# A change to a kernel

A Trainium2 kernel in raw Bass. Each change is traced through the code before it is run; then its result is given, and at the end why.

## The inputs

From the reference program:

~~~python
D_MODEL = 1024
BATCH = 1
SEQ = 256
DEPTH = 2
N_META = 16
N_EVEN = (DEPTH + 1) // 2
N_ODD = DEPTH // 2
EPS = 1e-5
D_SSD = D_MODEL // 2
SSD_HEADDIM = 64
SSD_HEADS = D_SSD // SSD_HEADDIM
SSD_GROUPS = 2
SSD_STATE = 128
SSD_CONV = 5
SSD_CHUNK = 128
SSD_CONV_DIM = D_SSD + 2 * SSD_GROUPS * SSD_STATE
D_DIFF = D_MODEL // 2
DIFF_HEADDIM = 64
DIFF_HEADS = D_DIFF // (2 * DIFF_HEADDIM)
ROPE_THETA = 500000.0
ROPE_DIM = DIFF_HEADDIM // 4
Q_BLOCK = 128
IN_AB = D_SSD + SSD_CONV_DIM + 2 * SSD_HEADS + 3 * D_DIFF
D_HYENA = D_MODEL
HYENA_SHORT = 3
HYENA_BANDS = 16
HYENA_EMB = 2 * HYENA_BANDS + 1
HYENA_FILTER_WIDTH = 64
HYENA_SHIFT = 0.05
HYENA_TARGET = 1e-2
HYENA_FAST_DECAY = 0.3
HYENA_SLOW_DECAY = 1.5
D_FF = 2816
N_EXPERTS = 8
TOP_K = 2
D_FF_EXPERT = 3584
kernel_name = 'hybrid_ssd_diffattn_hyena_moe_encoder'
F32 = jnp.float32
~~~

The reference program's inputs, by name, type and shape:

~~~text
x: float32 [1, 256, 1024]
meta_tokens: float32 [16, 1024]
norm_mix_even: float32 [1, 1024]
w_in_ab: float32 [1, 1024, 3088]
ssd_conv_w: float32 [1, 5, 1024]
ssd_conv_b: float32 [1, 1024]
ssd_a_log: float32 [1, 2, 8]
ssd_dt_bias: float32 [1, 2, 8]
ssd_d: float32 [1, 2, 8]
ssd_norm_w: float32 [1, 512]
diff_lambda: float32 [1, 4, 64]
diff_subln_w: float32 [1, 128]
w_out_ab: float32 [1, 1024, 1024]
norm_ffn_even: float32 [1, 1024]
ffn_w_gate: float32 [1, 1024, 2816]
ffn_w_up: float32 [1, 1024, 2816]
ffn_w_down: float32 [1, 2816, 1024]
norm_mix_odd: float32 [1, 1024]
hy_w_in: float32 [1, 1024, 3072]
hy_b_in: float32 [1, 3072]
hy_conv_w: float32 [1, 3, 3072]
hy_conv_b: float32 [1, 3072]
hy_f_w1: float32 [1, 33, 64]
hy_f_b1: float32 [1, 64]
hy_f_w2: float32 [1, 64, 64]
hy_f_b2: float32 [1, 64]
hy_f_w3: float32 [1, 64, 64]
hy_f_b3: float32 [1, 64]
hy_f_w4: float32 [1, 64, 2048]
hy_f_freq: float32 [1, 3, 64]
hy_skip: float32 [1, 1024]
hy_w_out: float32 [1, 1024, 1024]
hy_b_out: float32 [1, 1024]
norm_ffn_odd: float32 [1, 1024]
moe_router: float32 [1, 1024, 8]
moe_w_gate: float32 [1, 8, 1024, 3584]
moe_w_up: float32 [1, 8, 1024, 3584]
moe_w_down: float32 [1, 8, 3584, 1024]
final_norm: float32 [1024]
~~~

## The kernel

This version passes the check below. Parts that the changes do not touch are left out, as marked.

~~~python
from contextlib import ExitStack
import math
import numpy as np
import concourse.bass as bass
from concourse import mybir
F32 = mybir.dt.float32
F32R = mybir.dt.float32r
BF16 = mybir.dt.bfloat16
I32 = mybir.dt.int32
ALU = mybir.AluOpType
ACT = mybir.ActivationFunctionType
AX = mybir.AxisListType
P = 128
# ... lines 14 to 16 left out
META = 16
# ... lines 18 to 27 left out
FEXP = 3584
NE = 8
# ... lines 30 to 33 left out
CAP = 128
WIDE = 512
STAGES = FEXP // WIDE
LATER = 2 * SEQ // (CAP + 1)
# ... lines 38 to 42 left out
C_NME, C_CW, C_CB, C_SNW, C_SUB, C_NFE, C_NMO, C_BIN, C_SKIP, C_BOUT, C_A = 0, 8, 48, 56, 60, 61, 69, 77, 101, 109, 117
# ... lines 44 to 48 left out
K_AT = {}
# ... lines 50 to 55 left out
def shape_constants():
    f32 = np.float32
    c = np.zeros((P, K_ALL), f32)
    def put(name, a):
        at, n = K_AT[name]
        c[:a.shape[0], at:at + n] = a.reshape(a.shape[0], n)
# ... lines 62 to 113 left out
class Steps:
    def __init__(self, eng, chain):
        self.eng, self.chain, self.count, self.i, self.per = eng, chain, {}, None, {}
    def __call__(self, ins, sem=None):
        sem = self.chain if sem is None else sem
        ins.then_inc(sem, 1)
        n = self.count[id(sem)] = self.count.get(id(sem), 0) + 1
        self.eng.wait_ge(sem, n if self.i is None or id(sem) not in self.per else self.per[id(sem)] * self.i + n)
# ... lines 122 to 126 left out
    def end(self, times):
# ... lines 128 to 131 left out
def tile_order():
# ... lines 133 to 167 left out
    for h in range(ATT):
        add("at", 3 * h, 3)
# ... lines 170 to 182 left out
    add("down", 0, 8)
# ... lines 184 to 200 left out
ORDER = tile_order()
NUMBER = {key: n for n, key in enumerate(ORDER)}
CREDIT = {"hy": 8, "gate": 4, "up": 4}
def trunk(nc, A, out):
    ctx = ExitStack()
    with ctx:
        sems = {}
        def sem(name):
            if name not in sems:
                sems[name] = ctx.enter_context(nc.semaphore(name))
            return sems[name]
        def sb(name, shape, dt=F32):
            return ctx.enter_context(nc.sbuf_tensor(name, shape, dt))
        ps = [ctx.enter_context(nc.psum_tensor(f"ps{i}", [P, 512], F32)) for i in range(8)]
        bank = [ps[(len(ORDER) + 2 + b) % 8] for b in range(8)]
# ... lines 216 to 240 left out
        def overlay(name, at, *dims):
            with ExitStack() as early:
                if at:
                    early.enter_context(nc.sbuf_tensor(name + "_at", [P, at], F32))
                return early.enter_context(nc.sbuf_tensor(name, [P] + list(dims), F32R))
# ... lines 246 to 249 left out
        with ExitStack() as early:
            raw = early.enter_context(nc.sbuf_tensor("raw", [P, 6, 2048], F32))
        w_lo = sb("w_lo", [P, 6, 2048], F32R)
        w_hi = sb("w_hi", [P, 6, 2048], F32R)
        xg_hi = sb("xg_hi", [P, KT, CAP], F32R)
        xg_lo = sb("xg_lo", [P, KT, CAP], F32R)
        eh_hi = sb("eh_hi", [P, 4, CAP], F32R)
        eh_lo = sb("eh_lo", [P, 4, CAP], F32R)
# ... lines 258 to 261 left out
        esg = sb("esg", [P, WIDE])
        eh = sb("eh", [P, WIDE])
# ... lines 264 to 270 left out
        osb2 = raw[:, 0, :].rearrange("p (t d) -> p t d", t=2)
        def const(name, *dims):
            at, n = K_AT[name]
            a = ktab[:, at:at + n]
# ... lines 275 to 277 left out
        CK, SK, CI, SI, US, WC = const("ck", 2), const("sk", 2), const("ci", 2), const("si", 2), const("us", 2), const("wc", KT)
# ... lines 279 to 281 left out
        def area(at, a, b=None, c=None):
            n = a * (b or 1) * (c or 1)
            assert at + n <= arena_n, (at, n)
            v = arena[:, at:at + n]
# ... lines 286 to 316 left out
        KR = area(0, 2, D)
        KI = area(2048, 2, D)
        kfb = area(6144, 3, 2 * D)
        KE = area(12288, 2, D)
        KO = area(14336, 2, D)
# ... lines 322 to 368 left out
        def last_tile(n):
# ... lines 370 to 376 left out
            if n < B_HY:
                return ("down", (n - B_DN) // 2 * 2 + (n - B_DN) % 2)
# ... lines 379 to 382 left out
        moe = {n: A[n] for n in ("moe_w_gate", "moe_w_up", "moe_w_down")}
        @block.sync
        def _(sp):
            for tt in range(2):
                sp.dma_start(xtok[:, tt, :], A["x"][0, tt * P:(tt + 1) * P, :]).then_inc(sem(f"x{tt}_in"), 16)
            sp.dma_start(prow[C_NME:C_NME + KT, 0, :], A["norm_mix_even"].rearrange("e (t p) -> (e t) p", p=P)).then_inc(sem("nme_in"), 16)
            for n, (src, k) in enumerate(stream[0:2]):
                sp.dma_start(slot(n, k), src).then_inc(slot_in[n % RING], 16)
            rows = [(0, C_CW, A["ssd_conv_w"].rearrange("e k (t p) -> (e k t) p", p=P)),
# ... lines 392 to 404 left out
            for k in range(SHORT):
                rows.append((1, 24 * k, A["hy_conv_w"][0, k:k + 1, D:].rearrange("e (t p) -> (e t) p", p=P)))
                rows.append((1, 24 * k + 16, A["hy_conv_w"][0, k:k + 1, 0:D].rearrange("e (t p) -> (e t) p", p=P)))
            for which, at, src in rows:
                sp.dma_start(prow[at:at + src.shape[0], which, :], src).then_inc(sem("param_in"), 16)
            for k, name in enumerate(("hy_f_b1", "hy_f_b2", "hy_f_b3")):
                sp.dma_start(prow[k:k + 1, 2, 0:64], A[name]).then_inc(sem("param_in"), 16)
            sp.dma_start(prow[3:6, 2, 0:64], A["hy_f_freq"][0]).then_inc(sem("param_in"), 16)
            assert len(rows) + 4 == 24
            for n, (src, k) in enumerate(stream):
                if n < 2:
                    continue
                if n >= RING:
                    sp.wait_ge(sem("tile_ready"), NUMBER[last_tile(n - RING)] + 1)
                if n == B_DN + 4:
                    sp.dma_start(win, A["k_window"]).then_inc(sem("filter_in"), 16)
                    sp.wait_ge(sem("xn2_ready"), KT)
                    sp.dma_start(fw4[0:64, :], A["hy_f_w4"][0]).then_inc(sem("filter_in"), 16)
                sp.dma_start(slot(n, k), src).then_inc(slot_in[n % RING], 16)
            sp.wait_ge(sem("hyena_done"), 1)
            def load_gu(j, S, e, s, wait):
                if wait:
                    sp.wait_ge(sem("gu_used"), 4 * S + (j - 3))
                src = moe[("moe_w_gate", "moe_w_up")[j // 2]][0, bass.ds(e, 1), WIDE * (j % 2):WIDE * (j % 2) + WIDE, WIDE * s:WIDE * s + WIDE]
                dst = raw[:, j, :].rearrange("p (k n) -> p k n", k=4)
                sp.dma_start(dst, src.rearrange("e (k p) n -> p (e k) n", p=P)).then_inc(sem(f"unit_in{j}"), 16)
            def load_d(j, S, e, s, wait):
                if wait:
                    sp.wait_ge(sem("d_used"), 2 * S + (j - 1))
                src = moe["moe_w_down"][0, bass.ds(e, 1), WIDE * s + 256 * j:WIDE * s + 256 * j + 256, :]
                dst = raw[:, 4 + j, :].rearrange("p (k n) -> p k n", k=2)
                sp.dma_start(dst, src.rearrange("e (k p) n -> p (e k) n", p=P)).then_inc(sem(f"unit_in{4 + j}"), 16)
            def item(i, e, before=None):
                first = before is None
                for j in range(4):
                    load_gu(j, STAGES * i, e, 0, not first)
                for j in range(2):
                    if first:
                        load_d(j, 0, e, 0, False)
                    else:
                        load_d(j, STAGES * i - 1, before, STAGES - 1, True)
                for s in range(1, STAGES):
                    for j in range(4):
                        load_gu(j, STAGES * i + s, e, s, True)
                    for j in range(2):
                        if s > 1 or not first:
                            load_d(j, STAGES * i + (s - 1), e, s - 1, s > 1 or not first)
            item(0, 0)
            with sp.Fori(1, NE) as i:
                item(i, i, i - 1)
            sp.wait_ge(sem("later_table"), 1)
            more = sp.value_load(tab[0:1, 0:1], min_val=0, max_val=LATER)
            with sp.If(more > 0):
                with sp.Fori(0, more) as j:
                    before = sp.value_load(tab[0:1, bass.ds(j + 1, 1)], min_val=0, max_val=NE - 1)
                    e = sp.value_load(tab[0:1, bass.ds(j + 2, 1)], min_val=0, max_val=NE - 1)
# ... lines 461 to 467 stand in the diff
                    c = slice(512 * half, 512 * half + 512)
                    sp.dma_start(out[0, tt * P:(tt + 1) * P, c], osb2[:, tt, c]).then_inc(sem("out_done"), 16)
            sp.wait_ge(sem("out_done"), 64)
        @block.gpsimd
        def _(pool):
            g = Steps(pool, sem("pool_chain"))
            g(nc.gpsimd.memset(ones[:], 1.0), sem("pool_consts"))
            g(nc.gpsimd.memset(eps[:], EPS), sem("pool_consts"))
            g(nc.gpsimd.memset(xsum, 1.0), sem("pool_consts"))
            g(nc.gpsimd.memset(ind[:], 0.0))
            g(nc.gpsimd.memset(ind[:, 3:4], 1.0), sem("pool_consts"))
            pool.wait_ge(sem("table_in"), 32)
            for h in range(HEADS):
                pool.wait_ge(sem("dt_ready"), 1)
                if h >= 2:
                    pool.wait_ge(sem("m_ready"), h - 1)
                for tt, (t0, n) in enumerate(TOKS):
                    g(nc.gpsimd.tensor_scalar(W1[0:n, h % 2, tt, :], UB[0:n, tt, :], dtw[0:n, 4, 16 * tt + 8 + h:16 * tt + 9 + h],
                                              None, ALU.mult), sem("w1_ready"))
                for j in ((), (), (0,), (1,), (2,), (3,), (4,), (5, 6, 7))[h]:
                    pool.wait_ge(used("proj"), 13 + j)
                    g(nc.gpsimd.tensor_tensor(by_cos[:, j, :], qk[:, j, :], cosT, ALU.mult), sem("by_cos"))
            for lt in range(2):
                pool.wait_ge(sem("kt_scaled"), lt + 1)
                g(nc.gpsimd.tensor_tensor(KO[:, lt, :], kfb[:, lt, 0:D], kfb[:, lt, D:2 * D], ALU.subtract), sem("ko_ready"))
            g(nc.gpsimd.memset(late, 0.0))
            pool.wait_ge(sem("coef_ready"), 1)
            pool.wait_ge(sem("v_ready"), 1)
            for m in range(1, META + 1):
                c = slice(META - m, META)
                v_m = hyc[:, 8:16, META - m:META - m + 1].to_broadcast([P, KT, m])
                g(nc.gpsimd.tensor_tensor(latep[:, :, 0:m], coefn[:, :, 0:m], v_m, ALU.mult))
                g(nc.gpsimd.tensor_tensor(late[:, :, c], late[:, :, c], latep[:, :, 0:m], ALU.add), sem("late_ready") if m == META else None)
            for k in range(4):
                half, ft = k // 2, k % 2
                c = slice(512 * half, 512 * half + 512)
                pool.wait_ge(sem("prod_ready"), 4 * k + 4)
                g(nc.gpsimd.tensor_tensor(YR[:, ft, c], prod[:, 0, :], prod[:, 1, :], ALU.subtract), sem("spec_ready"))
                g(nc.gpsimd.tensor_tensor(YI[:, ft, c], prod[:, 2, :], prod[:, 3, :], ALU.add), sem("spec_ready"))
        @block.scalar
        def _(act):
# ... lines 509 to 511 left out
            def copy(group, k, dst, part=P, cols=slice(0, T), scale=1.0):
                t = ready(act, group, k)
                a(nc.scalar.activation(dst, t[0:part, cols], ACT.Copy, scale=scale), used(group))
# ... lines 515 to 521 left out
            def turned_in(k):
                t = ready(act, "xin", k)
                if k < 4:
                    tt, half = k // 2, k % 2
                    a(nc.scalar.activation(hT[:, 4 * half:4 * half + 4, META + P * tt:META + P * tt + P],
                                           t[:, :].rearrange("p (a b) -> p a b", a=4), ACT.Copy), used("xin"))
                else:
                    a(nc.scalar.activation(hT[:, :, 0:META], t[:, 0:P].rearrange("p (a b) -> p a b", a=8), ACT.Copy), used("xin"))
# ... lines 530 to 543 left out
            def parameters():
                t = ready(act, "param", 0)
                a(nc.scalar.activation(par[:, C_CW:C_A], t[:, C_CW:C_A], ACT.Copy))
                a(nc.scalar.activation(par[:, C_HCW:C_B], t[:, C_HCW:C_B], ACT.Copy))
                a(nc.scalar.activation(par[0:64, C_FV:C_FV + 6], t[0:64, C_FV:C_FV + 6], ACT.Copy), used("param"))
# ... lines 549 to 589 left out
            a(nc.scalar.activation(dtw[:, 6, 0:32], t[:, 0:32], ACT.Copy))
            a(nc.scalar.activation(dtw[0:META, 6, 32:48], t[0:META, 32:48], ACT.Copy), used("cs"))
# ... lines 592 to 596 left out
            def decay_rows(h):
                for way, dst in ((0, M[:, h % 4]), (1, RB[:, h % 2])):
# ... lines 599 to 601 left out
                    for tt, (t0, n) in enumerate(TOKS):
                        a(nc.scalar.activation(dst[0:n, tt, :], t[0:n, 0:T], ACT.Relu, scale=-1.0,
# ... lines 604 to 637 left out
            def turned_map(h):
                for kt, (k0, n) in enumerate(TOKS):
                    copy("at", 3 * h + kt, aT[0:n, h % 2, kt, :], n)
# ... lines 641 to 668 left out
            def ring_high(n, i=0, k=KT):
                act.wait_ge(slot_in[n % RING], 16 * (n // RING + 1) + 16 * i)
                nc.scalar.activation((ring_hi if n < B_HY else ring_hi2)[:, n % 2, 0:256 * k], ring[:, n % RING, 0:256 * k], ACT.Copy).then_inc(sem("ring_high"), 1)
# ... lines 672 to 682 left out
            def norm_high(first):
                for k in range(KT):
                    act.wait_ge(sem("xn_plain"), first + k + 1)
                    nc.scalar.activation(xn_hi[:, k, :], xn[:, k, :], ACT.Copy).then_inc(sem("xn_high"), 1)
# ... lines 687 to 696 left out
            with act.Fori(0, 5) as i:
# ... lines 698 to 700 left out
                a.end(5)
# ... lines 702 to 706 left out
            for d in range(8):
                if d % 2 == 0:
                    act.wait_ge(sem("half_done"), d // 2 + 1)
                else:
                    act.wait_ge(sem("tile_ready"), NUMBER[("down", d)] + 1)
                if d < 6:
                    ring_high(B_DN + d + 2, 0, 11)
                if d % 2:
                    squares("down", "squares3", d - 1)
                    squares("down", "squares3", d)
# ... lines 717 to 723 left out
            for k in range(8):
                ft, half = k // 4, k % 2
                dst = KR if k % 4 < 2 else KI
                copy("kspec", k, dst[:, ft, 512 * half:512 * half + 512], P, slice(0, 512))
# ... lines 728 to 732 left out
            def first_tap(i, b):
# ... lines 734 to 737 left out
                if isinstance(i, int):
                    column, o = (lambda at: par[:, at + j:at + j + 1]), hyc[:, j, :]
                else:
                    column, o = (lambda at: par[:, bass.ds(j + at, 1)]), hyc[:, bass.ds(j, 1), :].rearrange("p a t -> p (a t)")
                a(nc.scalar.activation(pad[:, b, 1:1 + T], ps[n % 8][:, 0:T], ACT.Identity, bias=column(C_BIN)), used("hy"))
                a(nc.scalar.activation(o, pad[:, b, 0:T], ACT.Identity, bias=column(C_HCB), scale=column(C_HCW)), sem("tap0_ready"))
            with act.Fori(0, 2) as i:
# ... lines 745 to 749 left out
                a.end(2)
# ... lines 751 to 758 left out
            def high_gu(j, S):
                act.wait_ge(sem(f"unit_in{j}"), 16 * S + 16)
                nc.scalar.activation(w_hi[:, j, :], raw[:, j, :], ACT.Copy).then_inc(sem("gu_high"), 1)
            def high_d(j, S):
                act.wait_ge(sem(f"unit_in{4 + j}"), 16 * S + 16)
                nc.scalar.activation(w_hi[:, 4 + j, :], raw[:, 4 + j, :], ACT.Copy).then_inc(sem("d_high"), 1)
# ... lines 765 to 778 left out
            def silu(S):
                act.wait_ge(sem("gu_used"), 4 * S + 2)
                nc.scalar.activation(esg[:], bank[0][:, :], ACT.Silu).then_inc(sem("sg_ready"), 1)
            def turned_high(S):
                act.wait_ge(sem("turned"), S + 1)
                nc.scalar.activation(eh_hi[:].rearrange("p a b -> p (a b)"), bank[2][:, :], ACT.Copy).then_inc(sem("eh_high"), 1)
            def gathered_high(i):
                for half in range(2):
                    act.wait_ge(sem("gather_ready"), 2 * i + half + 1)
                    nc.scalar.activation(xg_hi[:, 4 * half:4 * half + 4, :].rearrange("p a b -> p (a b)"), bank[6 + half][:, :],
                                         ACT.Copy).then_inc(sem("xg_high"), 1)
            def result_high(n):
                act.wait_ge(sem("d_used"), 2 * STAGES * n)
                for half in range(2):
                    c = slice(512 * half, 512 * half + 512)
                    nc.scalar.activation(ye_hi[:, c], bank[4 + half][:, :], ACT.Identity, scale=gslot[:, 0:1]).then_inc(sem("ye_high"), 1)
            def scatter_table(i):
                act.wait_ge(sem("sel_turned"), i + 1)
                nc.scalar.activation(SELT[:], bank[3][:, 0:SEQ], ACT.Copy).then_inc(sem("selt_ready"), 1)
                nc.scalar.activation(gslot[:], bank[3][:, SEQ:SEQ + 1], ACT.Copy).then_inc(sem("gslot_ready"), 1)
            def item(i, first=False):
                S = STAGES * i
                if not first:
                    high_gu(0, S)
                    high_gu(1, S)
                gathered_high(i)
                if not first:
                    high_gu(2, S)
                    high_gu(3, S)
                for s in range(STAGES):
                    if s == 1 and not first:
                        act.wait_ge(sem("gslot_ready"), i)
                        result_high(i)
                    if s == 4:
                        scatter_table(i)
                    if s or not first:
                        high_d(0, S + (s - 1))
                        turned_high(S + (s - 1))
                        high_d(1, S + (s - 1))
                    silu(S + s)
                    if s < STAGES - 1:
                        for j in range(4):
                            high_gu(j, S + (s + 1))
            item(0, True)
            with act.Fori(1, NE) as i:
                item(i)
            act.wait_ge(sem("later_table"), 1)
            more = act.value_load(tab[0:1, 0:1], min_val=0, max_val=LATER)
            with act.If(more > 0):
# ... lines 828 to 836 stand in the diff
            for c in range(4):
                act.wait_ge(sem("comb_used"), 4 * more + (4 * NE - 3 + c))
                k = slice(2 * c, 2 * c + 2)
                nc.scalar.activation(sq[:, k, 0:SEQ], hT[:, k, META:T], ACT.Square).then_inc(sem("final_squares"), 1)
            for tt in range(2):
                act.wait_ge(sem("final_ss"), tt + 1)
                nc.scalar.activation(rstd[:, tt:tt + 1], bank[tt][:, 0:1], ACT.Sqrt, bias=eps[:, 0:1], scale=1.0 / D).then_inc(sem("final_root"), 1)
            act.wait_ge(sem("final_rstd"), 1)
            for tt in range(2):
                act.wait_ge(sem("final_turn"), 3 + tt)
                nc.scalar.activation(osb2[:, tt, 512:1024], bank[4 + tt][:, :], ACT.Identity, scale=rstd[:, tt:tt + 1]).then_inc(sem("out_ready_act"), 1)
        @block.vector
        def _(dve):
            v = Steps(dve, sem("dve_chain"))
            V = nc.vector
            def mult_add(out_, in0, scalar, in1, s=None, op0=ALU.mult, op1=ALU.add):
                v(V.scalar_tensor_tensor(out=out_, in0=in0, scalar=scalar, in1=in1, op0=op0, op1=op1), s)
            def norm(group, col, toks=slice(0, T), s=None, weights=par):
                n = toks.stop - toks.start
                dve.wait_ge(used(group), 1)
                v(V.reciprocal(rstd[:, 0:n], rstd[:, 0:n]))
                for k in range(KT):
                    mult_add(xn[:, k, 0:n], hT[:, k, toks], par[:, col + k:col + k + 1], rstd[:, 0:n], s, ALU.mult, ALU.mult)
            def square(lo, hi, s, toks=slice(0, T)):
                v(V.tensor_tensor(sq[:, lo:hi, toks], hT[:, lo:hi, toks], hT[:, lo:hi, toks], ALU.mult), s)
            v(V.memset(xp, 0.0))
            V.memset(crd[:, 0:1], 0.0).then_inc(used("up"), CREDIT["up"])
            V.memset(crd[:, 1:2], 0.0).then_inc(sem("taps_ready"), 8)
            v(V.memset(dtw, 0.0))
            row_squares = sq[:].rearrange("p k t -> p (k t)")[:, D:2 * D]
            dve.wait_ge(sem("pool_consts"), 4)
            dve.wait_ge(sem("x1_in"), 16)
            v(V.tensor_tensor(row_squares, xtok[:, 1, :], xtok[:, 1, :], ALU.mult))
            v(V.tensor_reduce(xsum[:, 1:2], row_squares, AX.X, ALU.add), sem("x1_sum"))
            t = ready(dve, "nme", 0)
            v(V.tensor_copy(par[:, C_NME:C_NME + KT], t[:, 0:KT]), used("nme"))
            dve.wait_ge(sem("x_root"), 1)
# ... lines 874 to 910 left out
            def filter_argument(k):
# ... lines 912 to 915 left out
                v(V.tensor_scalar(x1, x1, ROUND, None, ALU.subtract))
# ... lines 917 to 959 left out
            v(V.tensor_tensor(lam[:, 4:5], lam[:, 3:4], lam[:, 2:3], ALU.subtract))
# ... lines 961 to 964 left out
            def combine(item, k, dst, exps):
# ... lines 966 to 971 left out
                mult_add(dst, pk[:, 1, :], stat[:, k1, 3:4], pk[:, 0, :], sem("a_ready"))
# ... lines 973 to 986 left out
            def softmaxes(h):
                if h >= 2:
                    dve.wait_ge(used("at"), 3 * (h - 1))
# ... lines 990 to 1016 left out
            def ring_low(n, i=0, k=KT):
# ... lines 1018 to 1020 left out
                V.tensor_tensor(ring_lo[:, n % RING, c], ring[:, n % RING, c], high.bitcast(F32), ALU.subtract).then_inc(sem("ring_split"), 1)
# ... lines 1022 to 1024 left out
            def split_norm(col, s):
                for k in range(KT + 1):
# ... lines 1027 to 1029 left out
                    if k >= 1:
                        dve.wait_ge(sem("xn_high"), KT + k)
                        V.tensor_tensor(xn_lo[:, k - 1, :], xn[:, k - 1, :], xn_hi[:, k - 1, :].bitcast(F32), ALU.subtract).then_inc(sem(s), 1)
            def weighted_low(k, col):
                dve.wait_ge(sem("xn_high"), k + 1)
                V.scalar_tensor_tensor(out=xn_lo[:, k, :], in0=hT[:, k, :], scalar=par[:, col + k:col + k + 1], in1=xn_hi[:, k, :].bitcast(F32),
                                       op0=ALU.mult, op1=ALU.subtract).then_inc(sem("xn2_ready"), 1)
# ... lines 1037 to 1055 left out
            def up(i, b):
# ... lines 1057 to 1060 left out
                hi, lo = (a[:, 4 * i + b, :] if isinstance(i, int) else a[:, bass.ds(4 * i + b, 1), :].rearrange("p a t -> p (a t)")
# ... lines 1062 to 1064 left out
                v(V.tensor_tensor(lo, h, hi.bitcast(F32), ALU.subtract), sem("ffh_ready"))
# ... lines 1066 to 1072 left out
            with dve.Fori(0, 5) as i:
# ... lines 1074 to 1076 left out
                v.end(5)
# ... lines 1078 to 1083 left out
            for d in range(8):
                if d % 2:
                    for j in (d - 1, d):
                        t = ready(dve, "down", j)
                        v(V.tensor_tensor(ffp[:, j % 2, :], t[:, 0:T], rstd[:], ALU.mult))
                        v(V.tensor_tensor(hT[:, j, :], hT[:, j, :], ffp[:, j % 2, :], ALU.add), used("down"))
# ... lines 1090 to 1121 left out
            def taps(i, b):
# ... lines 1123 to 1126 left out
                else:
                    o = hyc[:, bass.ds(j, 1), :].rearrange("p a t -> p (a t)")
                    w1, w2 = par[:, bass.ds(j + C_HCW + 24, 1)], par[:, bass.ds(j + C_HCW + 48, 1)]
# ... lines 1130 to 1133 left out
            with dve.Fori(0, 2) as i:
# ... lines 1135 to 1139 left out
                v.end(2)
# ... lines 1141 to 1165 left out
            def low_gu(j, S):
                dve.wait_ge(sem("gu_high"), 4 * S + (j + 1))
                V.tensor_tensor(w_lo[:, j, :], raw[:, j, :], w_hi[:, j, :].bitcast(F32), ALU.subtract).then_inc(sem("gu_split"), 1)
            def low_d(j, S):
                dve.wait_ge(sem("d_high"), 2 * S + (j + 1))
                V.tensor_tensor(w_lo[:, 4 + j, :], raw[:, 4 + j, :], w_hi[:, 4 + j, :].bitcast(F32), ALU.subtract).then_inc(sem("d_split"), 1)
# ... lines 1172 to 1177 left out
            def turned_rows_low(half):
                group = ("xk", "xm")[half]
                for tt in range(2):
# ... lines 1181 to 1183 left out
                    v(V.scalar_tensor_tensor(out=xtk_lo[:, tt, c], in0=t[:, :], scalar=rs[:, tt:tt + 1], in1=xtk_hi[:, tt, c].bitcast(F32),
                                             op0=ALU.mult, op1=ALU.subtract), used(group))
# ... lines 1186 to 1209 left out
            v(V.tensor_tensor(by_tok(sh), by_tok(lg), over_e(m1[:, 0:2]), ALU.subtract), sem("logit_shift"))
# ... lines 1211 to 1213 left out
            def column(table, tt, i):
                return table[:, NI * tt + i:NI * tt + i + 1] if isinstance(i, int) else table[:, bass.ds(i + NI * tt, 1)]
# ... lines 1216 to 1235 left out
            def hidden(S):
                dve.wait_ge(sem("sg_ready"), S + 1)
                dve.wait_ge(sem("gu_used"), 4 * S + 4)
                V.tensor_tensor(eh[:], esg[:], bank[1][:, :], ALU.mult).then_inc(sem("h_ready"), 1)
            def turned_low(S):
                dve.wait_ge(sem("eh_high"), S + 1)
                V.tensor_tensor(eh_lo[:].rearrange("p a b -> p (a b)"), bank[2][:, :],
                                eh_hi[:].rearrange("p a b -> p (a b)").bitcast(F32), ALU.subtract).then_inc(sem("eh_split"), 1)
            def gathered_low(i):
                for half in range(2):
                    dve.wait_ge(sem("xg_high"), 2 * i + half + 1)
                    k = slice(4 * half, 4 * half + 4)
                    V.tensor_tensor(xg_lo[:, k, :].rearrange("p a b -> p (a b)"), bank[6 + half][:, :],
                                    xg_hi[:, k, :].rearrange("p a b -> p (a b)").bitcast(F32), ALU.subtract).then_inc(sem("xg_split"), 1)
            def result_low(n):
                for half in range(2):
                    c = slice(512 * half, 512 * half + 512)
                    dve.wait_ge(sem("ye_high"), 2 * n + (half - 1))
                    V.scalar_tensor_tensor(out=ye_lo[:, c], in0=bank[4 + half][:, :], scalar=gslot[:, 0:1], in1=ye_hi[:, c].bitcast(F32),
                                           op0=ALU.mult, op1=ALU.subtract).then_inc(sem("ye_split"), 1)
            def add_result(i, c):
                dve.wait_ge(sem("comb_ready"), 4 * i - 4 + c + 1)
                V.tensor_tensor(hT[:, 2 * c:2 * c + 2, META:T], hT[:, 2 * c:2 * c + 2, META:T],
                                bank[6 + c % 2][:, :].rearrange("p (a b) -> p a b", a=2), ALU.add).then_inc(sem("comb_used"), 1)
            def later_table():
                v(V.tensor_reduce(tabf[0:1, 0:1], flag[0:1, :], AX.X, ALU.add))
                v(V.tensor_tensor_scan(nth_at, flag, flag, 0.0, ALU.add, ALU.bypass))
                v(V.tensor_tensor(nth_at, nth_at, flag, ALU.subtract))
# ... lines 1264 to 1275 left out
            def item(i, first=False):
                S = STAGES * i
                if not first:
                    low_gu(0, S)
                    hidden(S - 1)
                    low_gu(1, S)
                gathered_low(i)
                if first:
                    later_table()
                else:
                    low_gu(2, S)
                    low_gu(3, S)
                for s in range(STAGES):
                    if s == 1 and not first:
                        result_low(i)
                    if s or not first:
                        low_d(0, S + (s - 1))
                        turned_low(S + (s - 1))
                        low_d(1, S + (s - 1))
                    if s == 1 and not first:
                        add_result(i, 0)
                        add_result(i, 1)
                    if s == 5:
                        dve.wait_ge(sem("sel_turned"), i + 1)
                        select(i + 1)
                        select_gates(i + 1)
                    if s < STAGES - 1:
                        low_gu(0, S + (s + 1))
                        hidden(S + s)
                        low_gu(1, S + (s + 1))
                        if s == 1 and not first:
                            add_result(i, 2)
                            add_result(i, 3)
                        low_gu(2, S + (s + 1))
                        low_gu(3, S + (s + 1))
            item(0, True)
            with dve.Fori(1, NE) as i:
                item(i)
            more = dve.value_load(tab[0:1, 0:1], min_val=0, max_val=LATER)
            with dve.If(more > 0):
                with dve.Fori(0, more) as j:
# ... lines 1317 to 1325 stand in the diff
                dve.wait_ge(sem("comb_used"), 4 * more + (4 * NE - 3 + c))
                for k in (2 * c, 2 * c + 1):
                    V.tensor_scalar(xn[:, k, 0:SEQ], hT[:, k, META:T], par[:, C_FIN + k:C_FIN + k + 1], None, ALU.mult).then_inc(sem("final_xn"), 1)
            dve.wait_ge(sem("final_root"), 2)
            V.reciprocal(rstd[:, 0:2], rstd[:, 0:2]).then_inc(sem("final_rstd"), 1)
            dve.wait_ge(sem("final_rstd"), 1)
            for tt in range(2):
                dve.wait_ge(sem("final_turn"), tt + 1)
                V.tensor_scalar(osb2[:, tt, 0:512], bank[2 + tt][:, :], rstd[:, tt:tt + 1], None, ALU.mult).then_inc(sem("out_ready_dve"), 1)
        @block.tensor
        def _(pe):
            def open_tile(group, k):
                n = NUMBER[(group, k)]
                if n >= 8:
                    g, j = ORDER[n - 8]
                    if g == "vspec":
                        pe.wait_ge(sem("prod_ready"), 2 * j + 2)
                    else:
                        pe.wait_ge(used(g), j + 1 + CREDIT.get(g, 0))
                return ps[n % 8]
            def close(ins):
                ins.then_inc(sem("tile_ready"), 1)
            def mm(o, l, r, start=True, stop=True):
                return nc.tensor.matmul(o, l, r, start=start, stop=stop)
            def product(o, hi, lo, moving, start, stop):
                mm(o, hi, moving[0], start, False)
                mm(o, hi, moving[1], False, False)
                return mm(o, lo, moving[0], False, stop)
            def split_block(n, k=KT):
                return [a.rearrange("p (k n) -> p k n", k=k) for a in ((ring_hi if n < B_HY else ring_hi2)[:, n % 2, 0:256 * k], ring_lo[:, n % RING, 0:256 * k])]
            def turn(o, src, n=P):
                return nc.tensor.transpose(o, src, ident[0:n, 0:n])
            def arrived(n):
                pe.wait_ge(slot_in[n % RING], 16 * (n // RING + 1))
            def linear(group, j0, n, rhs, cols=T, coming=None):
                arrived(n)
                w = slot(n)
# ... lines 1363 to 1480 left out
            def turn_map(h):
                pe.wait_ge(sem("a_ready"), 3 + 2 * h)
                for kt, (k0, m) in enumerate(TOKS):
                    o = open_tile("at", 3 * h + kt)
# ... lines 1485 to 1488 left out
            def values(h):
                o = open_tile("o", h)
                pe.wait_ge(used("at"), 3 * h + 3)
# ... lines 1492 to 1531 left out
            def spread(k, rows, row, part):
                o = open_tile("nb", k)
                close(mm(o[:, 0:T], sel8[0:rows, P * row:P * row + P], csr[0:rows, part, :]))
# ... lines 1535 to 1569 left out
            def swiglu_columns(i, c, first=False):
                for part in range(2):
# ... lines 1572 to 1574 left out
                    for j in range(2):
# ... lines 1576 to 1581 left out
                        for k in range(KT):
# ... lines 1583 to 1588 left out
                            last = product(o[:, 0:T], w_hi_[:, k, m], w_lo_[:, k, m], (xn_hi[:, k, :], xn_lo[:, k, :]), k == 0, k == KT - 1)
# ... lines 1590 to 1596 left out
            for b in range(4):
                for half in range(2):
# ... lines 1599 to 1601 left out
                    if half == 0:
                        o2 = [open_tile("down", 2 * b + j) for j in range(2)]
                    for j in range(2):
                        for k in range(11):
# ... lines 1606 to 1608 left out
                            last = product(o2[j][:, 0:T], w_hi_[:, k, m], w_lo_[:, k, m], (ffh_hi[:, 11 * half + k, :], ffh_lo[:, 11 * half + k, :]),
# ... lines 1610 to 1624 left out
            for c in range(2 * KT):
                at = 2 * META * (c % KT) + META * (c // KT)
                lags = slice(HALF, T) if c < KT else slice(T, ZT)
                last = mm(o[:, at:at + META], fw4[0:64, P * c:P * c + P], fin[0:64, lags])
            close(last)
            for k in range(8):
                pe.wait_ge(sem("ke_ready" if k % 4 < 2 else "ko_ready"), 2)
                f = slice(P * (k // 4), P * (k // 4) + P)
                table, src = (CK, KE) if k % 4 < 2 else (SK, KO)
                o = open_tile("kspec", k)
                for tt in range(2):
                    last = mm(o[:, :], table[:, tt, f], src[:, tt, 512 * (k % 2):512 * (k % 2) + 512], tt == 0, tt == 1)
# ... lines 1637 to 1648 left out
            with pe.Fori(0, 3) as i:
                for b in range(4):
# ... lines 1651 to 1653 left out
                    for j in range(2):
                        pe.wait_ge(used("hy"), 8 * i + 2 * b + j + 1)
                        o = ps[(base_hy + 2 * b + j) % 8]
                        for k in range(KT):
                            m = slice(P * j, P * j + P)
                            last = product(o[:, 0:T], w_hi_[:, k, m], w_lo_[:, k, m], (xn_hi[:, k, :], xn_lo[:, k, :]), k == 0, k == KT - 1)
# ... lines 1660 to 1697 left out
                pe.wait_ge(sem("squares4"), k + 1)
                for tt in range(2):
                    last = mm(o[:, tt:tt + 1], sq[:, k, META + P * tt:META + P * tt + P], ones[:, 0:1], k + tt == 0, k + tt == KT)
                if k == KT - 1:
                    close(last)
            pe.wait_ge(sem("router_in"), 16)
            for b in range(4):
                linear("ho", 2 * b, B_HO + b, xn, SEQ, coming=sem("yh_ready") if b == 0 else None)
                if b >= 1:
                    for k in (2 * b - 2, 2 * b - 1):
                        turn_channel(k)
                if b >= 2:
                    for k in ((0, 1, 2, 3) if b == 2 else (4, 5)):
                        score_channel(k)
                        sum_channel(k)
            for k in (6, 7):
                turn_channel(k)
                score_channel(k)
                sum_channel(k)
            pe.wait_ge(sem("pick_ready"), 1)
            o = open_tile("pos", 0)
            pick = rt[:, 64:80]
            mm(o[:, 0:NE], US[:, 0, 0:P], pick[:, 0:NE])
            for st in range(2):
                mm(o[:, NE:2 * NE], US[:, st, P:2 * P], pick[:, NE * st:NE * st + NE], st == 0, st == 1)
            for st in range(2):
                last = mm(o[:, 16:24], ones[:], pick[:, NE * st:NE * st + NE], st == 0, st == 1)
            close(last)
            def gate_up(j, S):
                pe.wait_ge(sem("gu_split"), 4 * S + (j + 1))
                w = [a[:, j, :].rearrange("p (k n) -> p k n", k=4) for a in (w_hi, w_lo)]
                for k in range(4):
                    kk = 4 * (j % 2) + k
                    last = product(bank[j // 2][:, :], xg_hi[:, kk, :], xg_lo[:, kk, :], [a[:, k, :] for a in w], kk == 0, kk == KT - 1)
                last.then_inc(sem("gu_used"), 1)
            def turn_hidden(S):
                pe.wait_ge(sem("h_ready"), S + 1)
# ... lines 1735 to 1748 stand in the diff
                if c == 0:
                    pe.wait_ge(sem("ye_split"), 2 * i)
                    pe.wait_ge(sem("selt_ready"), i)
                if c >= 2:
                    pe.wait_ge(sem("comb_used"), 4 * i - 4 + c - 1)
                for d in range(2):
                    o, cols = bank[6 + c % 2][:, SEQ * d:SEQ * d + SEQ], slice(P * (2 * c + d), P * (2 * c + d) + P)
                    mm(o, ye_hi[:, cols], SELT[:], True, False)
                    last = mm(o, ye_lo[:, cols], SELT[:], False, True)
                last.then_inc(sem("comb_ready"), 1)
            def gather(i):
                pe.wait_ge(sem("sel_ready"), 2 * i + 2)
                for d in range(KT):
                    if isinstance(i, int) and d == 4:
                        pe.wait_ge(used("xm"), 2)
                    for tt in range(2):
                        o = bank[6 + d // 4][:, CAP * (d % 4):CAP * (d % 4) + CAP]
                        mm(o, xtk_hi[:, tt, P * d:P * d + P], SEL[:, tt, :], tt == 0, False)
                        last = mm(o, xtk_lo[:, tt, P * d:P * d + P], SEL[:, tt, :], False, tt == 1)
                    if d % 4 == 3:
                        last.then_inc(sem("gather_ready"), 1)
            def turn_table(i):
                pe.wait_ge(sem("gcur_ready"), 2 * i + 2)
                for tt in range(2):
                    turn(bank[3][:, P * tt:P * tt + P], SEL[:, tt, :].bitcast(F32))
                for tt in range(2):
                    last = mm(bank[3][:, SEQ:SEQ + 1], SEL[:, tt, :].bitcast(F32), gcur[:, tt:tt + 1], tt == 0, tt == 1)
                last.then_inc(sem("sel_turned"), 1)
            def item(i, first=False):
                S = STAGES * i
                gather(i)
                if not first:
                    down(S - 2)
                pe.wait_ge(sem("xg_split"), 2 * i + 2)
                for s in range(STAGES):
                    gate_up(0, S + s)
                    if s or not first:
                        turn_hidden(S + (s - 1))
                    gate_up(1, S + s)
                    if s == 1 and not first:
                        add_result(i, 0)
                        add_result(i, 1)
                    gate_up(2, S + s)
                    gate_up(3, S + s)
                    if s == 1 and not first:
                        add_result(i, 2)
                        add_result(i, 3)
                    if s == 3:
                        turn_table(i)
                    if s == 0 and not first:
                        down(S - 1, end=True)
                    elif 0 < s < STAGES - 1:
                        down(S + (s - 1), begin=s == 1)
            pe.wait_ge(used("logit"), 1)
            pe.wait_ge(used("pos"), 1)
            pe.wait_ge(used("xk"), 2)
            item(0, True)
            with pe.Fori(1, NE) as i:
                item(i)
            pe.wait_ge(sem("later_table"), 1)
            more = pe.value_load(tab[0:1, 0:1], min_val=0, max_val=LATER)
            with pe.If(more > 0):
# ... lines 1811 to 1819 stand in the diff
            for half in range(2):
                for c in (2 * half, 2 * half + 1):
                    pe.wait_ge(sem("final_squares"), c + 1)
                    for tt in range(2):
                        for k in (2 * c, 2 * c + 1):
                            last = mm(bank[tt][:, 0:1], sq[:, k, P * tt:P * tt + P], ones[:, 0:1], k == 0, k == KT - 1)
                        if c == 3:
                            last.then_inc(sem("final_ss"), 1)
                pe.wait_ge(sem("final_xn"), 4 * half + 4)
                for tt in range(2):
                    for k in range(4):
                        last = turn(bank[2 + 2 * half + tt][:, P * k:P * k + P], xn[:, 4 * half + k, P * tt:P * tt + P])
                    last.then_inc(sem("final_turn"), 1)
_INS = ["x", "meta_tokens", "norm_mix_even", "w_in_ab", "ssd_conv_w", "ssd_conv_b", "ssd_a_log", "ssd_dt_bias", "ssd_d",
        "ssd_norm_w", "diff_lambda", "diff_subln_w", "w_out_ab", "norm_ffn_even", "ffn_w_gate", "ffn_w_up", "ffn_w_down",
        "norm_mix_odd", "hy_w_in", "hy_b_in", "hy_conv_w", "hy_conv_b", "hy_f_w1", "hy_f_b1", "hy_f_w2", "hy_f_b2",
        "hy_f_w3", "hy_f_b3", "hy_f_w4", "hy_f_freq", "hy_skip", "hy_w_out", "hy_b_out", "norm_ffn_odd", "moe_router",
        "moe_w_gate", "moe_w_up", "moe_w_down", "final_norm"]
def kernel(**inputs):
    import numpy as _np
    import concourse.bacc as _bacc
    from concourse import mybir as _mybir
    from concourse.bass_utils import run_bass_kernel_spmd as _run
    nc = _bacc.Bacc("TRN2", target_bir_lowering=False, num_devices=1)
    arrays, args = {}, {}
    given = {name: _np.ascontiguousarray(inputs[name]) for name in _INS}
    for name, a in list(given.items()) + list(shape_constants().items()):
        arrays[f"in_{name}_dram"] = a
        args[name] = nc.dram_tensor(f"in_{name}_dram", a.shape, _mybir.dt.from_np(a.dtype), kind="ExternalInput").ap()
    out = nc.dram_tensor("out_0_dram", (1, SEQ, D), _mybir.dt.float32, kind="ExternalOutput").ap()
    trunk(nc, args, out)
    r = _run(nc, [arrays], core_ids=[0])
    return r.results[0]["out_0_dram"]
~~~

## The check

Each version is built for the chip and then run in the instruction-level simulator with its race detector on. The run must end, and the outputs must be finite and agree with the reference within bounds. A version can fail by a data race, a semaphore race, a deadlock, NaN or inf, wrong values, a read of memory that it has not written, or a refusal by the build. The simulator fills memory that was never written with NaN and refuses most reads of bytes that still belong to an earlier tile.

## Change 1, to the kernel above

~~~diff
--- before.py
+++ after.py
@@ -461,7 +461,10 @@
                     item(j + NE, e, before)
             last = sp.value_load(tab[0:1, bass.ds(more + 1, 1)], min_val=0, max_val=NE - 1)
             for j in range(2):
-                load_d(j, STAGES * more + (STAGES * NE - 1), last, STAGES - 1, True)
+                sp.wait_ge(sem("gu_used"), 4 * STAGES * more + (4 * (STAGES * NE - 1) + j + 1))
+                src = moe["moe_w_down"][0, bass.ds(last, 1), WIDE * (STAGES - 1) + 256 * j:WIDE * (STAGES - 1) + 256 * j + 256, :]
+                dst = raw[:, j, :].rearrange("p (k n) -> p k n", k=2)
+                sp.dma_start(dst, src.rearrange("e (k p) n -> p (e k) n", p=P)).then_inc(sem(f"unit_in{j}"), 16)
             for half, name in enumerate(("out_ready_dve", "out_ready_act")):
                 for tt in range(2):
                     sp.wait_ge(sem(name), tt + 1)
@@ -828,9 +831,11 @@
                 with act.Fori(0, more) as j:
                     item(j + NE)
             end = STAGES * more + (STAGES * NE - 1)
-            high_d(0, end)
-            turned_high(end)
-            high_d(1, end)
+            act.wait_ge(sem("turned"), end + 1)
+            nc.scalar.activation(xg_hi[:, 0:4, :].rearrange("p a b -> p (a b)"), bank[2][:, :], ACT.Copy).then_inc(sem("eh_high"), 1)
+            for j in range(2):
+                act.wait_ge(sem(f"unit_in{j}"), 16 * end + 32)
+                nc.scalar.activation(w_hi[:, j, :], raw[:, j, :], ACT.Copy).then_inc(sem("d_high"), 1)
             act.wait_ge(sem("gslot_ready"), more + NE)
             result_high(more + NE)
             sqrt_table()
@@ -1317,9 +1322,12 @@
                     item(j + NE)
             end = STAGES * more + (STAGES * NE - 1)
             hidden(end)
-            low_d(0, end)
-            turned_low(end)
-            low_d(1, end)
+            dve.wait_ge(sem("eh_high"), end + 1)
+            V.tensor_tensor(xg_lo[:, 0:4, :].rearrange("p a b -> p (a b)"), bank[2][:, :],
+                            xg_hi[:, 0:4, :].rearrange("p a b -> p (a b)").bitcast(F32), ALU.subtract).then_inc(sem("eh_split"), 1)
+            for j in range(2):
+                dve.wait_ge(sem("d_high"), 2 * end + (j + 1))
+                V.tensor_tensor(w_lo[:, j, :], raw[:, j, :], w_hi[:, j, :].bitcast(F32), ALU.subtract).then_inc(sem("d_split"), 1)
             result_low(more + NE)
             for c in range(4):
                 add_result(more + NE, c)
@@ -1735,14 +1743,14 @@
                 for j in range(4):
                     last = turn(bank[2][:, P * j:P * j + P], eh[:, P * j:P * j + P])
                 last.then_inc(sem("turned"), 1)
-            def down(S, begin=False, end=False):
+            def down(S, begin=False, end=False, units=(0, 1), at=4, rows=(eh_hi, eh_lo)):
                 pe.wait_ge(sem("eh_split"), S + 1)
-                for j in range(2):
+                for j in units:
                     pe.wait_ge(sem("d_split"), 2 * S + (j + 1))
-                    w = [a[:, 4 + j, :].rearrange("p (k n) -> p k n", k=2) for a in (w_hi, w_lo)]
+                    w = [a[:, at + j, :].rearrange("p (k n) -> p k n", k=2) for a in (w_hi, w_lo)]
                     for k in range(2):
                         for half in range(2):
-                            last = product(bank[4 + half][:, :], eh_hi[:, 2 * j + k, :], eh_lo[:, 2 * j + k, :],
+                            last = product(bank[4 + half][:, :], rows[0][:, 2 * j + k, :], rows[1][:, 2 * j + k, :],
                                            [a[:, k, 512 * half:512 * half + 512] for a in w], begin and j + k == 0, end and j + k == 2)
                     last.then_inc(sem("d_used"), 1)
             def add_result(i, c):
@@ -1811,9 +1819,10 @@
                 with pe.Fori(0, more) as j:
                     item(j + NE)
             end = STAGES * more + (STAGES * NE - 1)
-            down(end - 1)
+            down(end - 1, units=(0,))
             turn_hidden(end)
-            down(end, end=True)
+            down(end - 1, units=(1,))
+            down(end, end=True, at=0, rows=(xg_hi, xg_lo))
             i = more + NE
             for c in range(4):
                 add_result(i, c)
~~~

### Trace

1. The hunks, in order.
 - SP: the two `load_d` calls for the last stage become loads into `raw[:, 0]` and `raw[:, 1]`. They wait on `gu_used` and increment `unit_in0` and `unit_in1`.
 - ACT: `high_d`/`turned_high` for `end` become a copy of `bank[2]` into `xg_hi[:, 0:4]`, then copies of `raw[:, j]` into `w_hi[:, j]`. `eh_high` and `d_high` are still incremented.
 - DVE: `turned_low`/`low_d` for `end` now write `xg_lo[:, 0:4]` and `w_lo[:, 0:2]`. `eh_split` and `d_split` are kept.
 - PE `down`: gains `units`, `at` and `rows`, whose defaults equal the old text.
 - PE tail: `down(end - 1)` is split around `turn_hidden(end)`, and `down(end)` reads slots 0 and 1 and `xg_hi`/`xg_lo`.

2. Numbers. STAGES = 3584/512 = 7, NE = 8 and LATER = 512//129 = 3. With `more` = 0, `end` = 55; with `more` = 3, `end` = 76. The SP wait is 28·more + 4·55 + j + 1 = 4·end + j + 1, so 221 and 222 for `more` = 0.

3. Are slots 0 and 1 free when the new DMAs start? `raw` is allocated inside a `with ExitStack() as early` that closes before `sb("w_lo", ...)`. The two have the same shape and size, so `w_lo[:, j]` probably shares bytes with `raw[:, j]`. The release must therefore cover the PE reads of `w_lo`, not only the split. `gate_up(j, S)` ends with `last.then_inc(sem("gu_used"), 1)`, the (4S + j + 1)th increment. The wait value 4·end + j + 1 is thus the completion of `gate_up(j, end)`. That matmul waited on `gu_split` 4·end + j + 1, which DVE gives after reading `raw[:, j]` and after `gu_high`. Every reader of `raw`, `w_hi` and `w_lo` slot j is finished.

4. Does `unit_in{j}` count correctly? `load_gu(j, S)` ran for S = 0..end, which gives 16·(end + 1). The new load makes 16·end + 32, exactly what ACT waits for: 912 at `end` = 55. Could two DMAs be in flight on that semaphore? The earlier one's full count was awaited by `high_gu(j, end)`, upstream of the `gu_used` that SP waits on. Only one is in flight.

5. Shapes. The destination is `raw[:, j, :]` as k = 2, n = 1024, which is 2048 floats. The source is 256 rows by 1024, the same expression as `load_d` with s = 6. The PE view at `at + j` is again k = 2. The `xg_hi[:, 0:4, :]` flattening gives 4·128 = 512 columns, which matches `bank[2]`. The same views, dtype and bitcast already serve `gathered_high` and `gathered_low`.

6. May ACT overwrite `xg_hi[:, 0:4]`? Its readers are `gathered_low` (DVE) and `gate_up` (PE). `xg_split` was awaited by PE before stage 0. For `gate_up(3, end)`, DVE's `hidden(end)` waits for `gu_used` ≥ 4·end + 4 before it gives `h_ready`. `turn_hidden(end)` waits for `h_ready` end + 1, and ACT waits for `turned` end + 1. All `gate_up` work on the expert is complete on that chain. The DVE write of `xg_lo` follows its own `gu_used` wait in `hidden(end)`. No later gather reads either buffer, since the `Fori` loops have ended.

7. Does splitting `down(end - 1)` lose a wait? `down(end - 1, units=(0,))` still waits for `eh_split` ≥ end, so `turned_low(end - 1)` has finished reading `bank[2]` before `turn_hidden(end)` writes it. The second half then reads `eh_hi[:, 2:4]` and `eh_lo`. A rewrite of those by the final turned pair would be a race, but the final pair goes to `xg_hi`/`xg_lo`, so the old values survive. Its `eh_split` wait is already met, and `d_split` 2(end - 1) + 2 was supplied by `low_d(1, end - 1)` in the last trip, s = 6.

8. Accumulation in banks 4 and 5. `begin` stays False for all three calls. The stop flag falls at j + k = 2, that is j = 1, k = 1 of `down(end)`. The transpose between goes to `bank[2]`, another zero region: the Trainium skill's PSUM page limits the clear to the written bank. Row block `2 * j + k` runs 0..3 of `xg_hi`. The same 512 hidden rows are summed, each once.

9. Counters. `d_used` gains 1 + 1 + 2, so it reaches 2·(end + 1) = 112 for `more` = 0. `result_high(8)` waits for 2·7·8 = 112. `d_high` was 2·end after the items, and the new copies make it 2·end + 1 and 2·end + 2, as DVE waits. `d_split` and `eh_split` follow the same values.

10. Is there a cycle? SP's earlier `load_d(j, end - 1)` waits for `d_used` 2·end - 3 + j, given by `down(end - 2)` in the PE loop. SP then needs only `gate_up`. ACT ends its item with `silu(end)`, which needs `gu_used` 4·end + 2, and then waits for `turned`. DVE runs `hidden(end)` before waiting for `eh_high`. PE's unit 0 of `down(end - 1)` needs only splits from the last trip. Everything progresses.

11. `osb2` is `raw[:, 0, :]`, which now holds down weights, and probably `w_lo[:, 0]` too. DVE writes `osb2` after `final_turn`, as does ACT. PE issues those transposes after `down(end)`. The TensorE page states that matmuls complete in program order, and PE has also passed the `ye_split` wait, which rests on `d_used` 2·(end + 1) through `result_high`. ACT's and DVE's own reads of `raw[:, 0]` precede `d_split`, which PE awaited. The output writes therefore follow every reader and the DMA.

12. Banks afterwards. The final transposes write `bank[2]` after `down(end)` saw `eh_split` end + 1, which follows both readers. Banks 4 and 5 are freed through `ye_split`. Slots 4 and 5 get no further load, so no removed release is needed there.

13. Forecast. The riskiest access is the DMA into `raw[:, 0]`, whose bytes may be live as `w_lo[:, 0]`. It is closed by the `gu_used` wait at 4·end + j + 1. The overwrite of `xg_hi` is closed by `hidden(end)` → `h_ready` → `turned`. No printed line leaves a fault open, so the version should pass.

Verdict before the run: it passes the check (chance of passing: 91 in 100).

### Result

The version passed the check.

## Why change 1 passed

A near version failed with a data race:

~~~text
RaceCondition: Single-core race (core 0)
WRITE(eh_hi) without proper synchronization with prior op READ(eh_hi) which is PE instruction #7556, but this WRITE is only synchronized with PE instructions through #7551.
Prior Instruction I-10031 :  PE Matmult out=[dt.float32@ps1_set:[[512, 128], [1, 512]]] in=[dt.float32r@w_lo_set+8704:[[12288, 128], [1, 512]], dt.float32r@eh_hi_set:[[512, 128], [1, 128]]] start_tensor_calc=False stop_tensor_calc=False tile_size=(128, 128) tile_position=(0, 0) 
[cut]
~~~

From that version to this one:

~~~diff
--- before.py
+++ after.py
@@ -832,5 +832,6 @@
                     item(j + NE)
             end = STAGES * more + (STAGES * NE - 1)
-            turned_high(end)
+            act.wait_ge(sem("turned"), end + 1)
+            nc.scalar.activation(xg_hi[:, 0:4, :].rearrange("p a b -> p (a b)"), bank[2][:, :], ACT.Copy).then_inc(sem("eh_high"), 1)
             for j in range(2):
                 act.wait_ge(sem(f"unit_in{j}"), 16 * end + 32)
@@ -1322,5 +1323,7 @@
             end = STAGES * more + (STAGES * NE - 1)
             hidden(end)
-            turned_low(end)
+            dve.wait_ge(sem("eh_high"), end + 1)
+            V.tensor_tensor(xg_lo[:, 0:4, :].rearrange("p a b -> p (a b)"), bank[2][:, :],
+                            xg_hi[:, 0:4, :].rearrange("p a b -> p (a b)").bitcast(F32), ALU.subtract).then_inc(sem("eh_split"), 1)
             for j in range(2):
                 dve.wait_ge(sem("d_high"), 2 * end + (j + 1))
@@ -1741,12 +1744,12 @@
                     last = turn(bank[2][:, P * j:P * j + P], eh[:, P * j:P * j + P])
                 last.then_inc(sem("turned"), 1)
-            def down(S, begin=False, end=False, at=4):
+            def down(S, begin=False, end=False, units=(0, 1), at=4, rows=(eh_hi, eh_lo)):
                 pe.wait_ge(sem("eh_split"), S + 1)
-                for j in range(2):
+                for j in units:
                     pe.wait_ge(sem("d_split"), 2 * S + (j + 1))
                     w = [a[:, at + j, :].rearrange("p (k n) -> p k n", k=2) for a in (w_hi, w_lo)]
                     for k in range(2):
                         for half in range(2):
-                            last = product(bank[4 + half][:, :], eh_hi[:, 2 * j + k, :], eh_lo[:, 2 * j + k, :],
+                            last = product(bank[4 + half][:, :], rows[0][:, 2 * j + k, :], rows[1][:, 2 * j + k, :],
                                            [a[:, k, 512 * half:512 * half + 512] for a in w], begin and j + k == 0, end and j + k == 2)
                     last.then_inc(sem("d_used"), 1)
@@ -1817,7 +1820,8 @@
                     item(j + NE)
             end = STAGES * more + (STAGES * NE - 1)
+            down(end - 1, units=(0,))
             turn_hidden(end)
-            down(end - 1)
-            down(end, end=True, at=0)
+            down(end - 1, units=(1,))
+            down(end, end=True, at=0, rows=(xg_hi, xg_lo))
             i = more + NE
             for c in range(4):
~~~

The easiest place to break is the hidden-row buffer. `turn_hidden(end)` now runs before `down(end - 1, units=(1,))`, so `turned` at `end + 1` no longer shows that PE has finished reading `eh_hi`. In the kernel before the change, `down(end - 1)` stood wholly ahead of `turn_hidden(end)`; matmuls complete in program order, so the same semaphore covered those reads.

The version stays correct because ACT and DVE put the last turned rows in `xg_hi[:, 0:4, :]` and `xg_lo[:, 0:4, :]`, and `down(end, end=True, at=0, rows=(xg_hi, xg_lo))` reads them there. Those buffers are free: `hidden(end)` waits for `gu_used` at `4 * S + 4`, hence for the last `gate_up`, before it gives the `h_ready` that `turn_hidden(end)` needs.

The near version kept `turned_high(end)`, which writes `eh_hi` after `turned`, with all of `down(end - 1)` behind the transposes. Its message says so: the write is synchronized only through PE #7551, while Matmult #7556 reads `eh_hi`. Offset 8704 in `w_lo` is 4·2048 + 512: slot 4, second half, the fifth matmul of unit 0. So #7551 is likely the last transpose. The deciding rule, that another engine's write must wait for an increment at or after the last read, comes from code and message. `turned_low(end)` left `eh_lo` open likewise (not run).

On a chip. No chip run of this version is shown, and a pass in the simulator leaves that open.

The trace in hindsight. Step 7 decided it: the rewrite "would be a race, but the final pair goes to `xg_hi`/`xg_lo`"; step 6 then showed that target free. The near version's message confirms that hazard. The recount agrees: `gu_used` 221 and 222, `unit_in` 912, `d_used` 112, `load_d` waits 2·end - 3 + j. Steps 3 and 11 guessed that `raw` and `w_lo` share bytes ("probably"), but their ordering arguments hold either way. The pass settles, for the simulated run, the doubts over slots 0 and 1, the counters and a cycle.

When a producing step is moved ahead of part of an earlier consumer on the same engine, check whether its semaphore still covers that consumer's last read of the buffer being refilled; if not, the refill needs a wait that does cover that read, or another buffer whose readers that chain does cover.
